# A change to a kernel

A Trainium2 kernel in raw Bass. Each change is traced through the code before it is run; then its result is given, and at the end why.

## The inputs

From the reference program:

~~~python
D_MODEL = 2048
BATCH = 1
SEQ = 256
DEPTH = 2
N_MIXERS = 3
EPS = 1e-6
Q_BLOCK = 128
MLSTM_HEADS = 8
MLSTM_DV = D_MODEL // MLSTM_HEADS
MLSTM_DQK = MLSTM_DV // 2
MLSTM_CHUNK = 128
MLSTM_CONV = 3
MLSTM_QK_CH = 2 * MLSTM_HEADS * MLSTM_DQK
MLSTM_COLS = MLSTM_QK_CH + 2 * MLSTM_HEADS * MLSTM_DV + 4 * MLSTM_HEADS
MLA_HEADS = D_MODEL // 128
MLA_NOPE = 128
MLA_ROPE = 64
MLA_DV = 128
MLA_KV_RANK = 512
ROPE_BASE = 10000.0
MLA_COLS = MLA_HEADS * (MLA_NOPE + MLA_ROPE) + MLA_KV_RANK + MLA_ROPE
DIL_GROUPS = ((128, 1), (512, 4), (2048, 16))
DIL_HEADS = D_MODEL // 256
DIL_DH = 128
DIL_COLS = len(DIL_GROUPS) * 3 * DIL_HEADS * DIL_DH
N_EXPERTS = 16
N_GROUPS = 4
EXPERTS_PER_GROUP = N_EXPERTS // N_GROUPS
TOP_K = 2
D_EXPERT = D_MODEL // 4
kernel_name = "hybrid_mlstm_mla_dilated_moe_encoder"
~~~

The reference program's inputs, by name, type and shape:

~~~text
x: float32 [1, 256, 2048]
norm_mix: float32 [2, 2048]
norm_ffn: float32 [2, 2048]
a_w_in: float32 [1, 2048, 6176]
a_conv_w: float32 [1, 3, 2048]
a_gate_b: float32 [1, 32]
a_out_norm: float32 [1, 2048]
a_w_out: float32 [1, 2048, 2048]
b_w_in: float32 [1, 2048, 3648]
b_kv_norm: float32 [1, 512]
b_w_ukv: float32 [1, 512, 4096]
b_q_norm: float32 [1, 192]
b_k_norm: float32 [1, 192]
b_w_out: float32 [1, 2048, 2048]
c_w_in: float32 [0, 2048, 9216]
c_q_norm: float32 [0, 3, 128]
c_k_norm: float32 [0, 3, 128]
c_w_out: float32 [0, 1024, 2048]
router_w: float32 [2048, 16]
router_b: float32 [16]
moe_w_gate: float32 [2, 16, 2048, 512]
moe_w_up: float32 [2, 16, 2048, 512]
moe_w_down: float32 [2, 16, 512, 2048]
~~~

## The kernel

This version passes the check below. Parts that the changes do not touch are left out, as marked.

~~~python
import concourse.bass as bass
from concourse import mybir
from contextlib import ExitStack
P = 128
D = 2048
SEQ = 256
NT = SEQ // P
DC = D // P
EPS = 1e-6
UNIT_K = 4
UNIT_C = 512
RING = 8
HEADS_A = 8
DV_A = D // HEADS_A
DQK_A = DV_A // 2
QK_CH = 2 * HEADS_A * DQK_A
VW = DV_A + 2
# ... lines 18 to 59 left out
U_QK = 0
U_V = U_QK + 16
U_O = U_V + 16
# ... lines 63 to 104 left out
PLACE, TURN = places()
S_CKV = U_MOE0
S_PAIRS = S_CKV + 4
S_BOUT = S_PAIRS + 5 * (HEADS_B // 2)
S_ALL = S_BOUT + 16
ROW = 40
NORMS = ("n0", "n2")
TURNS = ("h", "n2")
N2_BANKS = (0, 4, 6, 2)
OVER_PE = (("gathered", 4 * OVER_PAIRS + 4), ("a_turned", OVER_PAIRS), ("sel_turned", OVER_PAIRS), ("y_done", 3 * OVER_PAIRS),
           ("scattered", 8 * OVER_PAIRS))
OVER_ACT = (("sig", OVER_PAIRS), ("at_ready", OVER_PAIRS), ("y_ready", 4 * OVER_PAIRS))
OVER_DVE = (("sel_ready", OVER_PAIRS + 1), ("xg_ready", 4 * OVER_PAIRS + 4), ("a_ready", 2 * OVER_PAIRS),
            ("sct_ready", OVER_PAIRS), ("x_added", 8 * OVER_PAIRS), ("y_low", 4 * OVER_PAIRS))
def pair_turn(l, i):
    return LAYER_PAIRS * l + i + (OVER_PAIRS if i >= MIDDLE else 0)
def gather_turn(l, i):
    return LAYER_GATHERS * l + i + (OVER_PAIRS + 1 if i >= MIDDLE else 0)
OUT_BANKS = (((6, 7), (0, 1), (2, 3), (0, 1)), ((6, 7), (4, 5), (1, 3), (0, 2)))
HEAD_ORDER = ((0, 0), (0, 1), (0, 2), (1, 0), (1, 1), (1, 2), (0, 3), (1, 3),
              (2, 0), (2, 1), (2, 2), (2, 3), (3, 0), (3, 1), (3, 2), (3, 3))
OUT_ORDER = ((0, 0), (0, 1), (0, 2), (1, 0), (1, 1), (1, 2), (2, 0), (2, 1),
             (0, 3), (1, 3), (2, 2), (2, 3), (3, 0), (3, 1), (3, 2), (3, 3))
N_PAIR = HEADS_B // 2
class Chain:
    def __init__(self, eng, sem, base=0):
        self.eng, self.sem, self.base, self.n = eng, sem, base, 0
    def __call__(self, ins):
        self.n += 1
        ins.then_inc(self.sem, 1)
        self.eng.wait_ge(self.sem, self.base + self.n)
def trunk(nc, w, out):
    f32 = mybir.dt.float32
    i32 = mybir.dt.int32
    ALU = mybir.AluOpType
    ACT = mybir.ActivationFunctionType
    AX = mybir.AxisListType
    ds = bass.ds
    ctx = ExitStack()
    with ctx:
        def sb(name, shape, dt=f32):
            return ctx.enter_context(nc.sbuf_tensor(name, shape, dt))
        sems = {}
        def sem(name):
            if name not in sems:
                sems[name] = ctx.enter_context(nc.semaphore(name))
            return sems[name]
        f32r = mybir.dt.float32r
        start = (nc.sbuf_base + 63) // 64 * 64
        top = [start]
        def at(name, offset, shape, dt=f32):
# ... lines 156 to 168 left out
        HI = [sb(f"HI{s}", [P, UNIT_K, UNIT_C], f32r) for s in range(2)]
        OV = [at(f"OV{s}", over_at + s * UNIT_K * UNIT_C * 4, [P, UNIT_K, UNIT_C]) for s in range(4)]
        OVER_DOUBLE = [at(f"OVD{s}", over_at + 2 * s * UNIT_K * UNIT_C * 4, [P, 2, UNIT_K, UNIT_C]) for s in range(2)]
        WIDE_DOUBLE = at("WIDED", over_at - 2 * UNIT_K * UNIT_C * 4, [P, 2, UNIT_K, UNIT_C])
        DOUBLE = {}
        ring, LO = [], []
        for s in range(RING):
            here = top[0]
            if s % 2 == 0:
                DOUBLE[s] = at(f"DOUBLE{s}", here, [P, 2, UNIT_K, UNIT_C])
            ring.append(sb(f"ring{s}", [P, UNIT_K, UNIT_C]))
            LO.append(at(f"LO{s}", here, [P, UNIT_K, UNIT_C], f32r))
# ... lines 181 to 186 left out
        SSQ = sb("SSQ", [P, 8])
# ... lines 188 to 197 left out
        PS = ctx.enter_context(nc.psum_tensor("PS", [P, 8, 512], f32))
# ... lines 199 to 201 left out
        AREA_W = 13760
        area_at = top[0]
        AREA = sb("AREA", [P, AREA_W])
# ... lines 205 to 224 left out
        a_ = carve(AREA, AREA_W, [
            ("QKT", (DC, SEQ)), ("VA", (NT, HEADS_A, VW)), ("R", (SEQ,)), ("COLT", (8, ROW)), ("MP", (8,)),
            ("RSEL", (2, 2 * SEQ)), ("KW", (2, P)), ("CS", (2, VW)), ("Z", (2, SEQ)),
            ("NS", (4, VW)), ("DEN", (8,)), ("DT", (2, SEQ)), ("OGS", (NT, UNIT_C))])
        a_["WG"] = a_["RSEL"][:, 0, :].rearrange("p (c n) -> p c n", c=DC)
        a_["T"] = a_["OGS"]
# ... lines 231 to 234 left out
        a_.update(carve(XNF, 2 * D, [
            ("PAD", (2, SEQ + 2)), ("CT", (2, SEQ)), ("SGC", (2, SEQ)), ("LI", (SEQ,)),
            ("LF", (SEQ,)), ("T1", (SEQ,)), ("T2", (SEQ,)), ("B", (SEQ,)), ("RQ", (4, SEQ))]))
# ... lines 238 to 246 left out
        DIAG = a_["R"].rearrange("p (t c) -> p t c", t=NT)
        SQUARE = a_["QKT"].rearrange("p a b -> p (a b)")[:, 0:D]
# ... lines 249 to 258 left out
        DOUBLE[RING] = at(f"DOUBLE{RING}", area_at + 4 * 9664, [P, 2, UNIT_K, UNIT_C])
        DOUBLE[WIDE] = at(f"DOUBLE{WIDE}", area_at, [P, 2, UNIT_K, UNIT_C])
# ... lines 261 to 290 left out
        def vec(at, n=1):
# ... lines 292 to 296 left out
        def unit_arrived(eng, u):
            eng.wait_ge(sem(f"unit_loaded_{PLACE[u]}"), 16 * TURN[u])
# ... lines 299 to 302 left out
        def in_double(u):
            return DOUBLE[PLACE[u] // 2 * 2][:, PLACE[u] % 2, :, :]
        def gate_rows(layer):
            return (w[n][layer].rearrange("e (q p k) f -> e q p (k f)", p=P, k=2 * UNIT_K)
# ... lines 307 to 309 left out
        def half(v, k):
            return v[:, UNIT_K * UNIT_C * k:UNIT_K * UNIT_C * (k + 1)]
# ... lines 312 to 319 left out
        def stream(s):
            return s if s < S_CKV else s - S_CKV + U_CKV
# ... lines 322 to 325 left out
        def _(sp):
            used = sem("unit_used")
            def unit(u, src, i=0):
                if U_CKV <= u < U_CKV + RING:
                    sp.wait_ge(used, U_MOE0 + in_turn(u - U_MOE0 - WIDE + ONCE) + 1)
                elif u >= RING:
                    sp.wait_ge(used, u - RING + 1 + 8 * i)
                slot = ring[PLACE[u]]
                sp.dma_start(flat(slot) if len(src.shape) == 2 else slot[:, :, 0:src.shape[-1]], src)\
                    .then_inc(sem(f"unit_loaded_{PLACE[u]}"), 16)
            def matrix(base, view, blocks, first_col):
# ... lines 337 to 340 left out
                if base == 0:
                    body(0)
                    small_loads()
                    base, first_col, blocks = base + 8, first_col + 2 * UNIT_C, blocks - 2
                if blocks == 2:
                    body(0)
                else:
                    with sp.Fori(0, blocks // 2) as i:
                        body(i)
            def k_view(m):
                return m.rearrange("(q k p) c -> q p k c", p=P, k=UNIT_K)
            def experts(layer, base):
                wg, wu = gate_rows(layer)
                wd = down_rows(layer)
                def room(k, units):
                    last = max(in_turn(before_in_slot(k + n)) for n in range(units))
                    sp.wait_ge(used, base + last + 1)
                def double(u, src):
                    sp.dma_start(flat4(DOUBLE[PLACE[u]]), src).then_inc(sem(f"unit_loaded_{PLACE[u]}"), 16)
                def single(u, src):
                    sp.dma_start(in_double(u).rearrange("p k c -> p (k c)"), half(src, u % 2))\
                        .then_inc(sem(f"unit_loaded_{PLACE[u]}"), 16)
                first = list(expert_sources(wg, wu, wd, 0))
                def early(k):
                    double(base + k, first[k // 2])
                def early_half(k):
                    single(base + k, first[k // 2])
                if layer == 0:
                    sp.wait_ge(used, U_AOUT)
# ... lines 370 to 375 left out
                for k in (0, 2, 4):
                    sp.wait_ge(used, base + k - RING + 2)
# ... lines 378 to 381 left out
                sp.wait_ge(used, base - 1)
                early_half(6)
                early_half(10)
                sp.wait_ge(used, base)
# ... lines 386 to 411 left out
            def small_loads():
                sp.dma_start(a_["WG"], w["a_w_in"][0].rearrange("(c p) n -> p c n", p=P)[:, :, QK_CH + 2 * D:])\
# ... lines 414 to 428 left out
            matrix(U_V, a_in, 4, QK_CH)
            matrix(U_O, a_in, 4, QK_CH + D)
            a_out = k_view(w["a_w_out"][0])
            for n, (b, k) in enumerate(HEAD_ORDER):
# ... lines 433 to 437 left out
            sp.wait_ge(used, U_CKV - WIDE + RING + ONCE + 2)
# ... lines 439 to 450 left out
            for n, (b, k) in enumerate(OUT_ORDER):
                unit(U_BOUT + n, b_out[k][:, :, ds(UNIT_C * b, UNIT_C)])
            experts(1, U_MOE1)
            for d in range(4):
                sp.wait_ge(sem("x_final"), 8 + 2 * d + 2)
                cols = slice(UNIT_C * d, UNIT_C * (d + 1))
# ... lines 457 to 459 left out
        def _(pool):
            pool.dma_start(VFF[:, :, :].rearrange("p l (q k) -> p l q k", k=2 * UNIT_K),
                           w["norm_ffn"].rearrange("l (q p k) -> p l q k", p=P, k=2 * UNIT_K)).then_inc(sem("gains_loaded"), 16)
            for part in WGP:
                pool.memset(part[:, :, :].bitcast(f32), 0.0).then_inc(sem("wg_zeroed"), 1)
            pool.memset(GBC[:, :], 0.0).then_inc(sem("wg_zeroed"), 1)
            for g in range(4):
                pool.wait_ge(sem("x0_hi"), g + 1)
                o = (slice(None), slice(4 * g, 4 * g + 4), slice(0, P))
                pool.tensor_tensor(XTL[o], XNT[:, g, :, :], XTH[o], ALU.subtract).then_inc(sem("x0_low"), 1)
            for n in range(8):
                g, t = divmod(n, NT)
                pool.wait_ge(sem("xt_hi"), n + 1)
                pool.tensor_tensor(pair_slots(HTL[:, t, g, 0:4 * P]), pair_slots(a_["T"][:, t, :]),
                                   head_slots(HTH, g, slice(t * P, (t + 1) * P)), ALU.subtract).then_inc(sem("xt_ready"), 1)
            for l in range(2):
                if l:
                    for n in range(8):
                        g, t = divmod(n, NT)
                        pool.wait_ge(sem("xt_hi"), 8 + n + 1)
                        o = (slice(None), slice(4 * g, 4 * g + 4), slice(t * P, (t + 1) * P))
# ... lines 481 to 490 left out
                with pool.If(flag > 0):
                    with pool.Fori(0, EXTRA) as q:
                        with pool.Fori(0, PAIRS) as i:
# ... lines 494 to 496 left out
                            for n, src in enumerate(srcs):
# ... lines 498 to 503 left out
        def _(pe):
            used = sem("unit_used")
            def turn_tokens(v, g, t, bank):
                for k in range(4):
                    c = 4 * g + k
                    last = pe.transpose(PS[:, bank, k * P:(k + 1) * P], v[:, t, c * P:(c + 1) * P], IDENT)
                last.then_inc(sem("turned"), 1)
            def three(out, l, r, first, last):
                pe.matmul(out, l[0], r[0], start=first, stop=False)
                pe.matmul(out, l[0], r[1], start=False, stop=False)
                return pe.matmul(out, l[1], r[0], start=False, stop=last)
            def token_unit(s, banks, lhs, k0, first, last, by_block=False, tokens=None, weights_first=False):
                n = width(s)
                high, low = HI[s % 2], LO[PLACE[stream(s)]]
                passes = [(0, high, "hi"), (1, high, "tokens"), (0, low, "weights")]
                if weights_first:
                    passes[1:] = passes[:0:-1]
                pe.wait_ge(sem("hi_ready"), s + 1)
                if tokens:
                    pe.wait_ge(sem(tokens[0]), tokens[2])
                for blocks in ([0], [1]) if by_block else ([0, 1],):
                    for p, (part, weights, what) in enumerate(passes):
                        if what == "tokens" and tokens:
                            pe.wait_ge(sem(tokens[1]), tokens[2])
                        if what == "weights":
                            pe.wait_ge(sem("lo_ready"), s + 1)
                        for kk in range(UNIT_K):
                            for t in blocks:
                                mm = pe.matmul(PS[:, banks[t], 0:n], lhs(k0 + kk, t)[part], weights[:, kk, 0:n],
                                               start=first and kk == 0 and p == 0, stop=last and kk == UNIT_K - 1 and p == 2)
                    if by_block and blocks == [0]:
                        mm.then_inc(sem("first_block"), 1)
                mm.then_inc(used, 1)
            def XTP(k, t):
                return XTH[:, k, t * P:(t + 1) * P], XTL[:, k, t * P:(t + 1) * P]
            def HTP(k, t):
                g, kk = divmod(k, 4)
                return HTH[:, 2 * g + kk // 2 + 8 * (kk % 2), t * P:(t + 1) * P], HTL[:, t, g, kk * P:(kk + 1) * P]
            def CKT(k, t):
                return CKH[:, k, t * P:(t + 1) * P], CKL[:, k, t * P:(t + 1) * P]
            def router_side(l, free, before):
                def turn(b):
                    for t in range(NT):
                        pe.wait_ge(sem(free), before + 2 * b + t + 1)
                        for k in range(4):
                            c = 4 * b + k
                            last = pe.transpose(PS[:, 4 + t, k * P:(k + 1) * P], X[:, t, c * P:(c + 1) * P], IDENT)
                        last.then_inc(sem("x_turned"), 1)
                def logits(b):
                    pe.wait_ge(sem("x_columns"), 8 * l + 2 * b + NT)
                    for g in range(4):
                        c = 4 * b + g
                        two = RW[:, c:c + 2, :] if g < 3 else RW[:, c - 1:c + 1, :]
                        mm = pe.matmul(PS[32 * g:32 * g + 32, 6, 0:SEQ], two.rearrange("p c e -> p (c e)"),
                                       XTF[l][:, c, :], start=(b == 0), stop=(b == 3))
                        if b == 3:
                            mm.then_inc(sem("logit_parts"), 1)
# ... lines 561 to 566 left out
                return turn, logits, logit_sums
# ... lines 568 to 589 left out
            for b in range(4):
                for n in range(4):
                    u = U_QK + 4 * b + n
                    pe.wait_ge(sem("hi_ready"), u + 1)
                    if b == 0:
                        pe.wait_ge(sem("x0_hi"), 4 + n + 1)
                    if b == 1 and n == 0:
                        pe.wait_ge(sem("roots_copied"), 1)
                    for p, (weights, tokens) in enumerate(((HI[u % 2], XTH), (HI[u % 2], XTL), (LO[PLACE[u]], XTH))):
                        if b == 0 and p == 1:
                            pe.wait_ge(sem("x0_low"), n + 1)
                            pe.wait_ge(sem("x1_low"), n + 1)
                        if p == 2:
                            pe.wait_ge(sem("lo_ready"), u + 1)
                        for ch in range(4):
                            if b >= 2 and n == 0 and p == 0:
                                pe.wait_ge(sem("qk_free"), 4 * (b - 2) + ch + 1)
                            for kk in range(UNIT_K):
                                k = UNIT_K * n + kk
                                last = pe.matmul(PS[:, 4 * (b % 2) + ch, 0:SEQ], weights[:, kk, ch * P:(ch + 1) * P],
                                                 tokens[:, k, :], start=k == 0 and p == 0, stop=k == DC - 1 and p == 2)
                    last.then_inc(used, 1)
                    if b == 0 and n == 2:
                        spread_roots()
            def v_block(b):
                if b < 2:
                    pe.wait_ge(sem("qk_free"), 10 + 2 * b)
                else:
                    pe.wait_ge(sem("v_free"), 2 * (b - 1))
                for n in range(4):
                    token_unit(U_V + 4 * b + n, (2 * (b % 2), 2 * (b % 2) + 1), XTP, UNIT_K * n, n == 0, n == 3)
            v_block(0)
            pe.wait_ge(sem("few_lo"), 1)
            pe.wait_ge(sem("qk_free"), 16)
            for k in range(DC):
                last = three(PS[:, 6, 0:SEQ], [v[:, k, :] for v in WGP], (XTH[:, k, :], XTL[:, k, :]), k == 0, k == DC - 1)
            last.then_inc(sem("gate_rows"), 1)
            v_block(1)
            v_block(2)
            pe.wait_ge(sem("scans_done"), 1)
            pe.wait_ge(sem("rows_ready_act"), 3)
            for n in range(8):
                c, q = divmod(n, 4)
                last = pe.transpose(PS[:, 7, n * ROW:(n + 1) * ROW], a_["RQ"][0:ROW, q, c * P:(c + 1) * P],
                                    IDENT[0:ROW, 0:ROW])
            last.then_inc(sem("cols_turned"), 1)
            v_block(3)
            VA, QKT = a_["VA"], a_["QKT"]
            for h in range(HEADS_A):
                def o_unit(n):
                    u = U_O + 2 * h + n
                    if n == 0 and h % 2 == 0:
                        pe.wait_ge(sem("o_free"), h + 2)
                    q = (2 * h + n) % 4
                    token_unit(u, (6, 7), XTP, UNIT_K * q, q == 0, q == 3)
                q_t = [QKT[:, h, c * P:(c + 1) * P] for c in range(2)]
                k_t = [QKT[:, 8 + h, c * P:(c + 1) * P] for c in range(2)]
                pe.wait_ge(sem("r_staged"), h + 1)
                if h % 2 and h > 1:
                    pe.wait_ge(sem("xt_tmp"), h - 1)
                for n in range(2):
                    last = pe.matmul(PS[:, 1, :], ONES_R[0:ROW, :], RS[n][0:ROW, :], start=(n == 0), stop=(n == 1))
                last.then_inc(sem("r_spread"), 1)
                if h:
                    pe.wait_ge(sem("intra_ready"), 4 * h)
                else:
                    pe.wait_ge(sem("v_free"), 2 * (D // UNIT_C))
                for c in range(2):
                    last = pe.transpose(PS[:, 2, c * P:(c + 1) * P], k_t[c], IDENT)
                last.then_inc(sem("k_turned"), 1)
                for c in range(2):
                    last = pe.matmul(PS[:, 0, c * P:(c + 1) * P], k_t[c], q_t[c], start=True, stop=True)
                last.then_inc(sem("scores_a"), 1)
                o_unit(0)
                if h:
                    pe.wait_ge(sem("inter_read"), h)
                pe.wait_ge(sem("kw_ready"), h + 1)
                for d in range(2):
                    last = pe.matmul(PS[:, 3 + d, 0:DV_A + 1], a_["KW"][:, d, :], VA[:, d, h, 0:DV_A + 1],
                                     start=True, stop=True)
                last.then_inc(sem("state_done"), 1)
                o_unit(1)
                pe.wait_ge(sem("state_ready"), h + 1)
                for d in range(2):
                    last = pe.matmul(PS[:, 3 + d, 0:DV_A + 1], q_t[1 - d], a_["CS"][:, d, 0:DV_A + 1],
                                     start=True, stop=True)
                last.then_inc(sem("inter_done"), 1)
                pe.wait_ge(sem("dt_ready"), h + 1)
                if h % 2 == 0 and h:
                    for t in range(NT):
                        pe.wait_ge(sem("xn_ready"), h - 1 + t)
                        turn_tokens(XN, h // 2 - 1, t, 1 - t)
                for j in range(4):
# ... lines 683 to 685 left out
                    pe.matmul(PS[:, (5, 2)[j % 2], 0:DV_A + 1], a_["DT"][:, d, c * P:(c + 1) * P],
                              VA[:, c, h, 0:DV_A + 1], start=True, stop=True).then_inc(sem("intra_done"), 1)
            def head_unit(k):
                b, n = HEAD_ORDER[k]
                token_unit(U_AOUT + k, OUT_BANKS[0][b], HTP, UNIT_K * n, n == 0, n == 3, k == 15, chunks("h", n))
            turn, logits, logit_sums = router_side(0, "aout_free", 0)
# ... lines 692 to 702 left out
            turn(0)
# ... lines 704 to 706 left out
            turn(1)
# ... lines 708 to 713 left out
            turn(2)
# ... lines 715 to 718 left out
            turn(3)
# ... lines 720 to 738 left out
            def experts(l, base):
                def order(n):
                    return n // 4 * 4 + 2 * (n % 2) + n // 2 % 2
                def gather(m, j, groups=range(4), first=False):
                    pe.wait_ge(sem(m + "sel_ready"), j + 1)
                    for g in groups:
                        bank = 2 + g % 2
                        if first:
# ... lines 747 to 765 left out
                def pair(m, j, g, following, arrived, slot, consumed, whole, prev, first=False):
                    def finished(mm, n):
                        mm.then_inc(consumed, 1)
                    if not first:
                        pe.wait_ge(sem(m + "xg_ready"), 4 * g + 4)
                    for q in range(2):
                        if first:
                            gather(m, g, (2 * q, 2 * q + 1), True)
                        for up in range(2):
                            for k in range(2):
                                if first and up == 0:
# ... lines 777 to 780 left out
                                for kk in range(UNIT_K):
                                    c = 8 * q + UNIT_K * k + kk
                                    for e in range(2):
                                        last = pe.matmul(PS[64 * e:64 * e + 64, up, :], m_["XG"][:, c, 64 * e:64 * e + 64],
                                                         slot(units[e])[:, kk, :], start=(c == 0), stop=(c == DC - 1))
                                        if kk == UNIT_K - 1:
# ... lines 787 to 838 left out
                for i in range(PAIRS):
# ... lines 840 to 854 left out
                    pair(m, pair_turn(l, i), gather_turn(l, i), ahead, arrived, lambda n: in_double(u0 + n), used, True,
# ... lines 856 to 862 left out
            for n in range(4):
                token_unit(S_CKV + n, (0, 1), XTP, UNIT_K * n, n == 0, n == 3, False, chunks("n2", n), True)
# ... lines 865 to 871 left out
            def q_unit(i, n):
                if n == 0 and i:
                    pe.wait_ge(sem("q_read"), 2 * i)
                token_unit(S_PAIRS + 5 * i + n, (6, 7), XTP, UNIT_K * n, n == 0, n == 3)
# ... lines 876 to 879 left out
            def out_unit(k):
                b, n = OUT_ORDER[k]
                token_unit(S_BOUT + k, OUT_BANKS[1][b], XTP, UNIT_K * n, n == 0, n == 3, k == 15, ("ot_hi", "ot_ready", n + 1))
# ... lines 883 to 896 left out
            def score(i):
# ... lines 898 to 903 left out
                for t in range(NT):
                    for p in range(2):
                        r = slice(ROPE * p, ROPE * (p + 1))
# ... lines 907 to 955 left out
            turn, logits, logit_sums = router_side(1, "bout_free", 0)
# ... lines 957 to 975 left out
            for b in range(3):
                turn(b)
# ... lines 978 to 980 left out
            turn(3)
# ... lines 982 to 986 left out
        def _(act):
# ... lines 988 to 994 left out
            def high(s):
                u, n = stream(s), width(s)
                unit_arrived(act, u)
                if s >= 2:
                    act.wait_ge(sem("unit_used"), stream(s - 2) + 1)
                act.activation(HI[s % 2][:, :, 0:n], ring[PLACE[u]][:, :, 0:n], ACT.Copy).then_inc(sem("hi_ready"), 1)
# ... lines 1001 to 1006 left out
            high(0)
            first_high(6)
            first_high(7)
            high(1)
            for t in range(NT):
# ... lines 1012 to 1014 left out
                act.activation(SQUARE, X[:, t, :], ACT.Square, accum_out=SSQ[:, t:t + 1]).then_inc(sem("squares"), 1)
            act.wait_ge(sem("means"), 1)
            act.activation(SSQ[:, 4:6], SSQ[:, 2:4], ACT.Sqrt).then_inc(sem("roots"), 1)
            def sigmoid(c):
                act.wait_ge(sem("conv_done"), c + 1)
                act.activation(a_["SGC"][:, c % 2, :], a_["CT"][:, c % 2, :], ACT.Sigmoid).then_inc(sem("conv_sig"), 1)
            for u in range(2, U_V + 4):
                high(u)
# ... lines 1023 to 1025 left out
                if u == 4:
                    act.wait_ge(sem("wg_loaded"), 16)
                    act.wait_ge(sem("wg_zeroed"), 2)
                    for y in range(2):
                        act.activation(gate_types(WGP[0], y), a_["WG"].rearrange("p c (d y h) -> p c d y h", d=2, y=2)[:, :, :, y, :],
# ... lines 1031 to 1033 left out
            high(U_V + 4)
            sigmoid(15)
            def v_copy(b):
                act.wait_ge(sem("unit_used"), U_V + 4 * b + 4)
                if b == 0:
                    act.wait_ge(sem("gate_rows"), 1)
                for t in range(NT):
                    act.activation(a_["VA"][:, t, 2 * b:2 * b + 2, 0:DV_A],
                                   PS[:, 2 * (b % 2) + t, :].rearrange("p (a b) -> p a b", a=2), ACT.Copy,
                                   scale=SSQ[:, 6 + t:7 + t])\
                        .then_inc(sem("v_free"), 1)
            high(U_V + 5)
            v_copy(0)
            act.wait_ge(sem("abs_ready"), 1)
            act.activation(a_["T1"][0:ROW, :], a_["T1"][0:ROW, :], ACT.Exp, scale=-1.0).then_inc(sem("gate_functions"), 1)
            act.wait_ge(sem("gate_functions"), 1)
            act.activation(a_["T1"][0:ROW, :], a_["T1"][0:ROW, :], ACT.Ln, bias=1.0).then_inc(sem("gate_functions"), 1)
            high(U_V + 6)
            act.wait_ge(sem("scans_done"), 1)
            RQ, R, MP = a_["RQ"], a_["R"], a_["MP"]
            for d in range(2):
                rows = slice(0, 32) if d == 0 else slice(32, ROW)
                c1, c2 = (0, 1) if d == 0 else (1, 0)
                act.activation(RQ[rows, 1, c2 * P:(c2 + 1) * P], R[rows, c2 * P:(c2 + 1) * P], ACT.Exp,
                               bias=MP[rows, 0:1], scale=-1.0)
                last = act.activation(RQ[rows, 3, c1 * P:(c1 + 1) * P], RQ[rows, 0, c1 * P:(c1 + 1) * P], ACT.Exp,
                                      bias=MP[rows, 1:2])
                last.then_inc(sem("rows_ready_act"), 1)
            act.activation(RQ[0:ROW, 2, :], a_["T2"][0:ROW, :], ACT.Exp, scale=-1.0).then_inc(sem("rows_ready_act"), 1)
            for u in range(U_V + 7, U_O + 1):
                high(u)
                if u % 4 == 1:
                    v_copy((u - U_V) // 4 - 1)
# ... lines 1067 to 1071 left out
            def high_heads(g):
                for t in range(NT):
                    act.wait_ge(sem("xt_tmp"), 2 * g + t + 1)
                    act.activation(head_slots(HTH, g, slice(t * P, (t + 1) * P)), pair_slots(a_["T"][:, t, :]), ACT.Copy)\
                        .then_inc(sem("xt_hi"), 1)
            for h in range(HEADS_A):
                u = U_O + 2 * h
                act.wait_ge(sem("k_turned"), h + 1)
                for d in range(2):
                    last = act.activation(a_["KW"][:, d, :], PS[:, 2, d * P:(d + 1) * P], ACT.Copy,
                                          scale=a_["COLT"][:, 4 * d + 3, h + 32 * d:h + 32 * d + 1])
                last.then_inc(sem("kw_ready"), 1)
                high(u + 1)
# ... lines 1085 to 1087 left out
                act.activation(a_["Z"], a_["Z"], ACT.Exp, scale=-1.0).then_inc(sem("decay_ready"), 1)
                act.wait_ge(sem("state_done"), h + 1)
                for d in range(2):
                    last = act.activation(a_["CS"][:, d, 0:DV_A + 1], PS[:, 3 + d, 0:DV_A + 1], ACT.Copy)
                last.then_inc(sem("state_ready"), 1)
                high(u + 2)
                if h % 2:
# ... lines 1095 to 1097 left out
                    for t in range(NT):
                        act.activation(a_["OGS"][:, t, :], PS[:, 6 + t, :], ACT.Sigmoid,
                                       scale=SSQ[:, 6 + t:7 + t]).then_inc(sem("o_free"), 1)
                for j in range(4):
                    act.wait_ge(sem("intra_done"), 4 * h + j + 1)
                    act.activation(a_["NS"][:, j, 0:DV_A + 1], PS[:, (5, 2)[j % 2], 0:DV_A + 1], ACT.Copy)\
# ... lines 1104 to 1106 left out
            high(U_AOUT + 1)
            high(U_AOUT + 2)
            head_roots(3)
            high(U_AOUT + 3)
            high(U_AOUT + 4)
            high_heads(3)
            def squares(l, free, before, b):
                for t in range(NT):
                    act.wait_ge(sem(free), before + 2 * b + t + 1)
                    xs = (slice(None), t, slice(UNIT_C * b, UNIT_C * (b + 1)))
                    act.activation(XN[xs], X[xs], ACT.Square, accum_out=SSB[:, t, b:b + 1])\
                        .then_inc(sem("square_parts"), 1)
            def rooted(n):
                act.wait_ge(sem("means"), n + 2)
                act.activation(SSQ[:, 4:6], SSQ[:, 2:4], ACT.Sqrt).then_inc(sem("roots"), 1)
            def sigmoid_table(n):
                act.wait_ge(sem("roots"), n + 2)
                act.activation(GBC[:, 0:1], SSQ[:, 4:5], ACT.Sigmoid)
            for n in range(5, 16):
                high(U_AOUT + n)
# ... lines 1127 to 1137 left out
            def experts(l, base):
                act.wait_ge(sem("logits"), l + 1)
                act.wait_ge(sem("ffn_norm"), 2 * l + 1)
                for t in range(NT):
                    act.activation(m_["SC"][:, t, :], PS[:, 7, N_EXP * t:N_EXP * (t + 1)], ACT.Sigmoid, scale=SSQ[:, 6 + t:7 + t])\
                        .then_inc(sem("scores"), 1)
                for g in range(4):
                    q, k = g // 2, UNIT_K * (g % 2)
                    for t in range(NT):
                        act.activation(XN[:, t, UNIT_C * g:UNIT_C * (g + 1)].rearrange("p (k j) -> p k j", k=UNIT_K),
                                       X[:, t, :].rearrange("p (q j k) -> p q k j", q=2, k=2 * UNIT_K)[:, q, k:k + UNIT_K, :],
                                       ACT.Copy, scale=SSQ[:, 6 + t:7 + t]).then_inc(sem("xn_ffn"), 1)
# ... lines 1150 to 1181 left out
            high(S_CKV)
            squares(0, "x_final", 0, 0)
            final_high(0)
            high(S_CKV + 1)
# ... lines 1186 to 1188 left out
            high(S_CKV + 2)
            final_high(2)
            squares(0, "x_final", 0, 3)
            high(S_CKV + 3)
# ... lines 1193 to 1196 left out
            high(S_PAIRS)
# ... lines 1198 to 1201 left out
            high(S_PAIRS + 1)
# ... lines 1203 to 1205 left out
            act.activation(SSQ[:, 4:6], SSQ[:, 2:4], ACT.Sqrt).then_inc(sem("ckv_roots"), 1)
# ... lines 1207 to 1210 left out
            high(S_PAIRS + 2)
# ... lines 1212 to 1254 left out
            for i in range(N_PAIR):
                s = S_PAIRS + 5 * i
                if i:
                    high(s + 1)
                    kv_copy(i - 1)
                    high(s + 2)
# ... lines 1261 to 1263 left out
                high(s + 3)
                if i >= 2:
                    o_copy(i - 2)
                high(s + 4)
                if i:
                    heads_copy(i - 1)
                high(s + 5)
# ... lines 1271 to 1276 left out
            high(S_BOUT + 1)
            kv_copy(7)
            high(S_BOUT + 2)
            probs_copy(6)
            roots(7)
            high(S_BOUT + 3)
            o_copy(6)
            high(S_BOUT + 4)
            heads_copy(7)
            high(S_BOUT + 5)
            exps(7)
            high(S_BOUT + 6)
            high(S_BOUT + 7)
            probs_copy(7)
            high(S_BOUT + 8)
            o_copy(7)
            out_high(3)
            for n in range(9, 13):
                high(S_BOUT + n)
            for b in range(4):
                if b < 3:
                    high(S_BOUT + 13 + b)
# ... lines 1299 to 1303 left out
        def _(dve):
            tt, ts, stt, red = dve.tensor_tensor, dve.tensor_scalar, dve.scalar_tensor_tensor, dve.tensor_reduce
# ... lines 1306 to 1310 left out
            def low(s):
                u, n = stream(s), width(s)
                dve.wait_ge(sem("hi_ready"), s + 1)
                tt(LO[PLACE[u]][:, :, 0:n], ring[PLACE[u]][:, :, 0:n], HI[s % 2][:, :, 0:n], ALU.subtract)\
                    .then_inc(sem("lo_ready"), 1)
# ... lines 1316 to 1327 left out
            def first_low(g):
                dve.wait_ge(sem("x0_hi"), 4 + g + 1)
                o = (slice(None), slice(4 * g, 4 * g + 4), slice(P, 2 * P))
# ... lines 1331 to 1341 left out
            ts(SSQ[:, 2:4], SSQ[:, 0:2], 1.0 / D, EPS, ALU.mult, ALU.add).then_inc(sem("means"), 1)
            dve.wait_ge(sem("x0_low"), 4)
            dve.wait_ge(sem("x1_low"), 4)
            link(dve.memset(a_["PAD"], 0.0))
            low(2)
            dve.wait_ge(sem("roots"), 1)
            link(dve.reciprocal(SSQ[:, 6:8], SSQ[:, 4:6]))
            ts(DIAG[:, 0, :], IDENT, SSQ[:, 6:7], None, ALU.mult)
            ts(DIAG[:, 1, :], IDENT, SSQ[:, 7:8], None, ALU.mult).then_inc(sem("diag_ready"), 1)
            PAD, CT, SGC = a_["PAD"], a_["CT"], a_["SGC"]
            def conv(c):
# ... lines 1353 to 1360 left out
                link(stt(CT[:, p, :], PAD[:, p, 0:SEQ], vec(V_CONV + c), CT[:, p, :], ALU.mult, ALU.add))
                stt(CT[:, p, :], PAD[:, p, 2:SEQ + 2], vec(V_CONV + 32 + c), CT[:, p, :], ALU.mult, ALU.add)\
                    .then_inc(sem("conv_done"), 1)
            def silu(c):
                dve.wait_ge(sem("conv_sig"), c + 1)
                stt(a_["QKT"][:, c, :], CT[:, c % 2, :], DQK_A ** -0.5 if c < HEADS_A else 1.0, SGC[:, c % 2, :],
                    ALU.mult, ALU.mult).then_inc(sem("qk_ready"), 1)
            for u in range(3, U_V + 4):
                low(u)
                if u == 4:
                    dve.wait_ge(sem("few_hi"), 2)
                    for y in range(2):
                        last = tt(gate_types(WGP[1], y), a_["WG"].rearrange("p c (d y h) -> p c d y h", d=2, y=2)[:, :, :, y, :],
# ... lines 1374 to 1379 left out
            low(U_V + 4)
            silu(15)
            low(U_V + 5)
            LI, LF, T1, T2, B, R, RQ, MP = (a_[n] for n in ("LI", "LF", "T1", "T2", "B", "R", "RQ", "MP"))
            dve.wait_ge(sem("gate_rows"), 1)
            dve.memset(a_["VA"][:, :, :, DV_A:VW], 1.0)
            dve.wait_ge(sem("gate_bias"), 64)
            dve.memset(RQ[0:ROW, :, :], 0.0)
            tt(LI[0:ROW, :], PS[0:ROW, 6, 0:SEQ], RSB[0:ROW, :], ALU.mult)
            link(tt(LF[0:ROW, :], PS[64:64 + ROW, 6, 0:SEQ], RSB[64:64 + ROW, :], ALU.mult))
            ts(LI[0:ROW, :], LI[0:ROW, :], GBC[0:ROW, 0:1], None, ALU.add)
            link(ts(LF[0:ROW, :], LF[0:ROW, :], GBC[0:ROW, 1:2], None, ALU.add))
            stt(T1[0:ROW, :], LF[0:ROW, :], -1.0, LF[0:ROW, :], ALU.mult, ALU.max).then_inc(sem("abs_ready"), 1)
            link(ts(LF[0:ROW, :], LF[0:ROW, :], 0.0, None, ALU.min))
            dve.wait_ge(sem("gate_functions"), 2)
            link(tt(LF[0:ROW, :], LF[0:ROW, :], T1[0:ROW, :], ALU.subtract))
            def span(v, d, c):
                rows = slice(0, 32) if d == 0 else slice(32, ROW)
                s = v[rows, c * P:(c + 1) * P]
                return s if d == 0 else s[:, ::-1]
            def one(v, d, at):
                rows = slice(0, 32) if d == 0 else slice(32, ROW)
                return v[rows, at:at + 1]
            for d in range(2):
                for c in range(2):
                    last = dve.tensor_tensor_scan(span(B, d, c), span(CON[:, C_ONE:C_ONE + SEQ], d, 0), span(LF, d, c), 0.0,
                                                  ALU.mult, ALU.add)
            link(last)
            link(tt(RQ[0:ROW, 0, :], LI[0:ROW, :], B[0:ROW, :], ALU.subtract))
            for d in range(2):
                c1 = d
                last = dve.tensor_tensor_scan(span(R, d, c1), span(CON[:, C_ONE:C_ONE + SEQ], d, 0),
                                              span(RQ[:, 0, :], d, c1), 0.0, ALU.mult, ALU.max)
            link(last)
            for d, at in ((0, P - 1), (1, P)):
                tt(one(MP, d, 0), one(B, d, at), one(R, d, at), ALU.add)
                last = ts(one(MP, d, 1), one(R, d, at), -1.0, None, ALU.mult)
            link(last)
            for d in range(2):
                c2 = 1 - d
                last = dve.tensor_tensor_scan(span(R, d, c2), span(CON[:, C_ONE:C_ONE + SEQ], d, 0),
                                              span(RQ[:, 0, :], d, c2), one(MP, d, 0), ALU.mult, ALU.max)
            link(last)
            link(tt(T2[0:ROW, :], B[0:ROW, :], R[0:ROW, :], ALU.add))
            dve.drain().then_inc(sem("scans_done"), 1)
            for u in range(U_V + 6, U_O):
                low(u)
            dve.wait_ge(sem("cols_turned"), 1)
            COLT, RSEL, Z, NS, DEN = (a_[n] for n in ("COLT", "RSEL", "Z", "NS", "DEN"))
            link(dve.tensor_copy(COLT, PS[:, 7, 0:8 * ROW].rearrange("p (a b) -> p a b", b=ROW)))
            def stage(h):
                for d in range(2):
                    last = ts(RS[0][0:ROW, d * SEQ:(d + 1) * SEQ], R[0:ROW, :],
                              CON[0:ROW, C_ID + 32 * d + h:C_ID + 32 * d + h + 1], None, ALU.mult)
                link(last)
                for d in range(2):
                    last = stt(RS[1][0:ROW, d * SEQ:(d + 1) * SEQ], R[0:ROW, :],
                               CON[0:ROW, C_ID + 32 * d + h:C_ID + 32 * d + h + 1], RS[0][0:ROW, d * SEQ:(d + 1) * SEQ],
                               ALU.mult, ALU.subtract)
                last.then_inc(sem("r_staged"), 1)
            def scale_heads(g):
                dve.wait_ge(sem("head_roots"), g + 1)
                link(dve.reciprocal(pair_sums(1, g), pair_sums(1, g)))
                dve.wait_ge(sem("o_free"), 2 + 2 * (g + 1))
                for t in range(NT):
                    for h in (2 * g, 2 * g + 1):
                        xb = XN[:, t, h * DV_A:(h + 1) * DV_A]
                        last = stt(xb, xb, SMA[:, 1, 8 * t + h:8 * t + h + 1],
                                   a_["OGS"][:, t, (h % 2) * DV_A:(h % 2 + 1) * DV_A], ALU.mult, ALU.mult)
                    last.then_inc(sem("xn_ready"), 1)
            def heads_turned(g, banks):
                for t in range(NT):
                    dve.wait_ge(sem("turned"), 2 * g + t + 1)
                    tt(a_["T"][:, t, :].rearrange("p (a b) -> p a b", a=4), ps4(banks[t]), vec4(V_OUT + 4 * g), ALU.mult)\
                        .then_inc(sem("xt_tmp"), 1)
            dve.tensor_copy(ONES_R[0:ROW, :], ONES[0:ROW, :])
# ... lines 1456 to 1459 left out
            for h in range(HEADS_A):
                def col(c, q, d):
                    return COLT[:, 4 * c + q, h + 32 * d:h + 32 * d + 1]
                u = U_O + 2 * h
                dve.wait_ge(sem("r_spread"), h + 1)
                for d in range(2):
                    for c in range(2):
                        last = stt(Z[:, d, c * P:(c + 1) * P], PS[:, 1, d * SEQ + c * P:d * SEQ + (c + 1) * P],
                                   col(c, 0, d), CON[:, C_MASK + d * P:C_MASK + (d + 1) * P], ALU.subtract, ALU.add)
# ... lines 1469 to 1476 left out
                tt(a_["DT"], Z, PS[:, 0:1, 0:SEQ].broadcast_to([P, 2, SEQ]), ALU.mult).then_inc(sem("dt_ready"), 1)
# ... lines 1478 to 1484 left out
                for d in range(2):
                    c = 1 - d
                    j = 2 * d + c
                    last = stt(NS[:, j, 0:DV_A + 1], PS[:, 3 + d, 0:DV_A + 1], col(c, 1, d),
                               NS[:, j, 0:DV_A + 1], ALU.mult, ALU.add)
# ... lines 1490 to 1493 left out
                den = NS[:, :, DV_A:DV_A + 1]
                link(stt(DEN[:, 0:4].unsqueeze(2), den, -1.0, den, ALU.mult, ALU.max))
# ... lines 1496 to 1500 left out
                for c in range(2):
                    last = ts(NS[:, c, 0:DV_A], NS[:, c, 0:DV_A], DEN[:, 4 + c:5 + c], None, ALU.mult)
                link(last)
                xh = [XN[:, c, h * DV_A:(h + 1) * DV_A] for c in range(2)]
                for c in range(2):
                    last = stt(xh[c], NS[:, 2 + c, 0:DV_A], DEN[:, 6 + c:7 + c], NS[:, c, 0:DV_A], ALU.mult, ALU.add)
                link(last)
                for c in range(2):
                    last = stt(NS[:, c, 0:DV_A], xh[c], 1.0, xh[c], ALU.mult, ALU.mult,
                               accum_out=SMA[:, 0, 8 * c + h:8 * c + h + 1])
                link(last)
                if h % 2:
                    ts(pair_sums(0, h // 2), pair_sums(0, h // 2), 1.0 / DV_A, EPS, ALU.mult, ALU.add)\
# ... lines 1514 to 1518 left out
            def add(l, free, until, b):
                for t in range(NT):
# ... lines 1521 to 1525 left out
                    tt(xs, PS[:, OUT_BANKS[l][b][t], :], xs, ALU.add).then_inc(sem(free), 1)
# ... lines 1527 to 1531 left out
            def rooted(n, out, routed=None):
                dve.wait_ge(sem("square_parts"), 8 * (n + 1))
                link(red(SSQ[:, 0:2], SSB[:, :, :], AX.X, ALU.add))
                ts(SSQ[:, 2:4], SSQ[:, 0:2], 1.0 / D, EPS, ALU.mult, ALU.add).then_inc(sem("means"), 1)
# ... lines 1536 to 1539 left out
                dve.reciprocal(out, SSQ[:, 4:6]).then_inc(sem("ffn_norm"), 1)
            def route(l):
# ... lines 1542 to 1545 left out
                link(tt(SR, SC, RB[:, :].unsqueeze(1).broadcast_to([P, NT, N_EXP]), ALU.add))
# ... lines 1547 to 1554 left out
                link(red(G3, G2.rearrange("p (a i) -> p a i", i=4), AX.X, ALU.add))
                link(stt(G5, G3, 1.5, SR.rearrange("p t e -> p (t e)"), ALU.is_lt, ALU.mult))
                link(red(G6[:, 0:8], G5.rearrange("p (a i) -> p a i", i=4), AX.X, ALU.add))
# ... lines 1558 to 1563 left out
                link(red(G6[:, 8:16], G2[:, 0:32].rearrange("p (a i) -> p a i", i=4), AX.X, ALU.add))
                link(ts(G6[:, 16:24], G6[:, 8:16], 0.5, None, ALU.is_lt))
                stt(MK[:, :, :].rearrange("p t (g e) -> p (t g) e", g=4), G3.rearrange("p (g e) -> p g e", g=grp), 1.5,
# ... lines 1567 to 1569 left out
                link(red(G5[:, 0:2], GATE, AX.X, ALU.add))
# ... lines 1571 to 1574 left out
                link(stt(KEY, pos, 1.0, MK[:, :, :], ALU.add, ALU.mult))
# ... lines 1576 to 1581 left out
            def experts(l):
                SEL, SELG, KEY, GATE = m_["SEL"], m_["SELG"], m_["KEY"], m_["GATE"]
                def chosen(out, i, first):
                    shape = [P, NT, 2, SLOTS]
                    slots = CON[:, ds(C_IOTA + first, SLOTS)].unsqueeze(1).unsqueeze(1).broadcast_to(shape)
                    return tt(out.rearrange("p t (e s) -> p t e s", e=2), slots,
                              KEY[:, :, ds(2 * i, 2)].unsqueeze(3).broadcast_to(shape), ALU.is_equal)
                def select(m, i, first):
                    chosen(SEL, i, first).then_inc(sem(m + "sel_ready"), 1)
                def select_again(m, j, i, first):
                    chosen(SELG, i, first)
                    dve.tensor_copy(m_["GP"], GATE[:, :, ds(2 * i, 2)])
                def add_block(m, j, d, counted):
                    for t in range(NT):
                        dve.wait_ge(sem(m + "scattered"), 8 * j + 2 * d + t + 1)
                        xs = X[:, t, d * UNIT_C:(d + 1) * UNIT_C]
                        tt(xs, PS[:, 2 + t, :], xs, ALU.add).then_inc(sem(counted), 1)
# ... lines 1599 to 1607 left out
                def lows(m, j):
                    for d in range(4):
                        dve.wait_ge(sem(m + "y_ready"), 4 * j + d + 1)
                        stt(YL[:, d, :], PS[:, 4 + d, :], m_["GS"], YH[:, d, :], ALU.mult, ALU.subtract)\
                            .then_inc(sem(m + "y_low"), 1)
                def pair(m, j, following, ahead, products, prev, i, first, low_parts=True):
                    select_again(m, j, i, first)
                    if following:
                        select(m, i + 1, first)
# ... lines 1617 to 1684 left out
            add(0, "aout_free", U_AOUT + 7, 0)
            low(U_AOUT + 8)
            add(0, "aout_free", U_AOUT + 8, 1)
# ... lines 1688 to 1692 left out
            add(0, "aout_free", U_AOUT + 12, 2)
# ... lines 1694 to 1696 left out
            add(0, "aout_free", U_AOUT + 16, 3)
            columns(0, V_FFN, 3)
            rooted(0, SSQ[:, 6:8], 0)
# ... lines 1700 to 1718 left out
            for t in range(NT):
                link(tt(b_["JUNK"][:, 0:RANK], CKV[:, t, :], CKV[:, t, :], ALU.mult))
                link(red(SSQ[:, t:t + 1], b_["JUNK"][:, 0:RANK], AX.X, ALU.add))
            ts(SSQ[:, 2:4], SSQ[:, 0:2], 1.0 / RANK, EPS, ALU.mult, ALU.add).then_inc(sem("ckv_means"), 1)
            low(S_PAIRS + 1)
            dve.wait_ge(sem("ckv_roots"), 1)
            link(dve.reciprocal(SSQ[:, 6:8], SSQ[:, 4:6]))
            for t in range(NT):
                ts(CKV[:, t, :], CKV[:, t, :], SSQ[:, 6 + t:7 + t], None, ALU.mult).then_inc(sem("ckv_normed"), 1)
# ... lines 1728 to 1740 left out
            link(red(MPB[:, 0:2], KRR, AX.X, ALU.add))
# ... lines 1742 to 1744 left out
            link(tt(KRR, KR, KRT, ALU.add))
            low(S_PAIRS + 5)
            def q_sums(i):
# ... lines 1748 to 1750 left out
                link(red(SS[:, 0:4], SQ[:, 0:NT * PAIR_Q].rearrange("p (a c) -> p a c", a=4), AX.X, ALU.add))
            def k_sums(i):
# ... lines 1753 to 1757 left out
                link(red(SS[:, 4:8], SQ[:, 0:4 * NOPE].rearrange("p (a c) -> p a c", a=4), AX.X, ALU.add))
                ss = SS[:, 4:8].rearrange("p (t h) -> p t h", t=NT)
                link(tt(ss, ss, MPB[:, :].unsqueeze(2).broadcast_to([P, NT, 2]), ALU.add))
                ts(SS, SS, 1.0 / DQ_B, EPS, ALU.mult, ALU.add).then_inc(sem("qk_means"), 1)
# ... lines 1762 to 1767 left out
            def nope(i, p):
                for t in range(NT):
                    stt(QN[p][:, t, :], QP[:, t, p * DQ_B:p * DQ_B + NOPE], RN[:, 2 * t + p:2 * t + p + 1], QG[:, 0:NOPE],
                        ALU.mult, ALU.mult)
                    stt(RQ_[:, t, p, :], QP[:, t, p * DQ_B + NOPE:(p + 1) * DQ_B], RN[:, 2 * t + p:2 * t + p + 1],
                        QG[:, NOPE:DQ_B], ALU.mult, ALU.mult)
                    stt(KN[p][:, t, :], KVP[:, 2 * (i % 2) + t, 2 * P * p:2 * P * p + NOPE],
# ... lines 1775 to 1777 left out
            def rotated(i):
                turned_ = [P, NT, 2, HALF]
                flat3 = lambda v: v.rearrange("p t h r -> p (t h) r")
                for t in range(NT):
                    for a in range(2):
                        o = slice(HALF * a, HALF * (a + 1))
                        c = slice(HALF * (1 - a), HALF * (2 - a))
# ... lines 1785 to 1788 left out
                tt(RQ_[:, :, :, :], ROT[:, :, :, :], ROS[:, :, :, :], ALU.add).then_inc(sem("qk_normed"), 2)
# ... lines 1790 to 1832 left out
            add(1, "bout_free", U_BOUT + 9, 0)
            add(1, "bout_free", U_BOUT + 10, 1)
            low(S_BOUT + 12)
            columns(1, V_FFN + 16, 0)
            add(1, "bout_free", U_BOUT + 12, 2)
# ... lines 1838 to 1842 left out
            add(1, "bout_free", U_BOUT + 16, 3)
            columns(1, V_FFN + 16, 3)
            rooted(2, SSQ[:, 6:8], 1)
# ... lines 1846 to 1861 left out
    at = p % 32 - np.where(p >= 96, N_EXP, 0)
# ... lines 1863 to 1882 left out
~~~

## The check

Each version is built for the chip and then run in the instruction-level simulator with its race detector on. The run must end, and the outputs must be finite and agree with the reference within bounds. A version can fail by a data race, a semaphore race, a deadlock, NaN or inf, wrong values, a read of memory that it has not written, or a refusal by the build. The simulator fills memory that was never written with NaN and refuses most reads of bytes that still belong to an earlier tile.

## Change 1, to the kernel above

~~~diff
--- before.py
+++ after.py
@@ -126,6 +126,7 @@
 OUT_ORDER = ((0, 0), (0, 1), (0, 2), (1, 0), (1, 1), (1, 2), (2, 0), (2, 1),
              (0, 3), (1, 3), (2, 2), (2, 3), (3, 0), (3, 1), (3, 2), (3, 3))
 N_PAIR = HEADS_B // 2
+V_TILED = {1: (4, 5), 2: (6, 7)}
 class Chain:
     def __init__(self, eng, sem, base=0):
         self.eng, self.sem, self.base, self.n = eng, sem, base, 0
@@ -611,11 +612,29 @@
                     last.then_inc(used, 1)
                     if b == 0 and n == 2:
                         spread_roots()
+            def row_tiled(s, first_rows, second_rows, k0, first, last):
+                high, low = HI[s % 2], LO[PLACE[stream(s)]]
+                pe.wait_ge(sem("hi_ready"), s + 1)
+                for p, (part, weights) in enumerate(((0, high), (1, high), (0, low))):
+                    if p == 2:
+                        pe.wait_ge(sem("lo_ready"), s + 1)
+                    for kk in range(UNIT_K):
+                        for t in range(NT):
+                            for r, banks in ((slice(0, 64), first_rows), (slice(64, P), second_rows)):
+                                mm = pe.matmul(PS[:, banks[t], :], XTP(k0 + kk, t)[part][r], weights[r, kk, :],
+                                               start=first and kk == 0 and p == 0, stop=last and kk == UNIT_K - 1 and p == 2)
+                mm.then_inc(used, 1)
             def v_block(b):
                 if b < 2:
                     pe.wait_ge(sem("qk_free"), 10 + 2 * b)
                 else:
                     pe.wait_ge(sem("v_free"), 2 * (b - 1))
+                if b in V_TILED:
+                    if b == 2:
+                        pe.wait_ge(sem("abs_ready"), 1)
+                    for n in range(4):
+                        row_tiled(U_V + 4 * b + n, (2 * (b % 2), 2 * (b % 2) + 1), V_TILED[b], UNIT_K * n, n == 0, n == 3)
+                    return
                 for n in range(4):
                     token_unit(U_V + 4 * b + n, (2 * (b % 2), 2 * (b % 2) + 1), XTP, UNIT_K * n, n == 0, n == 3)
             v_block(0)
@@ -628,9 +647,10 @@
             v_block(2)
             pe.wait_ge(sem("scans_done"), 1)
             pe.wait_ge(sem("rows_ready_act"), 3)
+            pe.wait_ge(sem("v_summed"), 2)
             for n in range(8):
                 c, q = divmod(n, 4)
-                last = pe.transpose(PS[:, 7, n * ROW:(n + 1) * ROW], a_["RQ"][0:ROW, q, c * P:(c + 1) * P],
+                last = pe.transpose(PS[:, 5, n * ROW:(n + 1) * ROW], a_["RQ"][0:ROW, q, c * P:(c + 1) * P],
                                     IDENT[0:ROW, 0:ROW])
             last.then_inc(sem("cols_turned"), 1)
             v_block(3)
@@ -654,6 +674,7 @@
                     pe.wait_ge(sem("intra_ready"), 4 * h)
                 else:
                     pe.wait_ge(sem("v_free"), 2 * (D // UNIT_C))
+                    pe.wait_ge(sem("v_summed"), 4)
                 for c in range(2):
                     last = pe.transpose(PS[:, 2, c * P:(c + 1) * P], k_t[c], IDENT)
                 last.then_inc(sem("k_turned"), 1)
@@ -1422,11 +1443,21 @@
             link(last)
             link(tt(T2[0:ROW, :], B[0:ROW, :], R[0:ROW, :], ALU.add))
             dve.drain().then_inc(sem("scans_done"), 1)
+            def v_sum(b):
+                for t in range(NT):
+                    dve.wait_ge(sem("v_free"), 2 * b + t + 1)
+                    vs = a_["VA"][:, t, 2 * b:2 * b + 2, 0:DV_A]
+                    stt(vs, PS[:, V_TILED[b][t], :].rearrange("p (a b) -> p a b", a=2), SSQ[:, 6 + t:7 + t], vs,
+                        ALU.mult, ALU.add).then_inc(sem("v_summed"), 1)
             for u in range(U_V + 6, U_O):
                 low(u)
+                if u == U_V + 9:
+                    v_sum(1)
+                if u == U_V + 13:
+                    v_sum(2)
             dve.wait_ge(sem("cols_turned"), 1)
             COLT, RSEL, Z, NS, DEN = (a_[n] for n in ("COLT", "RSEL", "Z", "NS", "DEN"))
-            link(dve.tensor_copy(COLT, PS[:, 7, 0:8 * ROW].rearrange("p (a b) -> p a b", b=ROW)))
+            link(dve.tensor_copy(COLT, PS[:, 5, 0:8 * ROW].rearrange("p (a b) -> p a b", b=ROW)))
             def stage(h):
                 for d in range(2):
                     last = ts(RS[0][0:ROW, d * SEQ:(d + 1) * SEQ], R[0:ROW, :],
~~~

### Trace

1. The hunks in order.
   - `V_TILED = {1: (4, 5), 2: (6, 7)}`: a table of second bank pairs.
   - `row_tiled`: splits each matmul at partition 64. Rows 0-63 go to `first_rows`, rows 64-127 to `second_rows`.
   - `v_block`: blocks 1 and 2 use it. Block 2 also waits on `abs_ready`.
   - Gate transposes: wait `v_summed` 2, then bank 7 becomes bank 5.
   - Head loop, h=0: adds a wait on `v_summed` 4.
   - `v_sum`: DVE adds the second banks into `VA`, called after `low(U_V + 9)` and `low(U_V + 13)`.
   - COLT copy: reads bank 5 instead of 7.

2. Arithmetic of `row_tiled`. For block 1, n=0, p=0, kk=0, t=0, the tile r=0:64 writes bank 2 with start set, and r=64:128 writes bank 4 with start set. With t=1 the banks are 3 and 5. At kk=1, p=1, p=2 and n=1..3, start is false. At n=3, p=2, kk=3, all four banks get stop. So each bank holds exactly one accumulation group over 4 units × 3 passes × 4 kk = 48 matmuls, and the two banks of a token tile sum to the old product. Each output is 512 fp32, one bank. Does one start clear another group's bits? It clears only its own bank, and the four banks are distinct.

3. Legality of the operands. `XTP(k0 + kk, t)[part][r]` is [64, 128] starting at partition 0 or 64, and `weights[r, kk, :]` is [64, 512] starting at the same partition. The output has 128 partitions from 0. The Trainium skill's TensorE page asks that the row tile follow the operands' start at 0/32/64/96, and both operands agree. The kernel also slices `slice(ROPE * p, ROPE * (p + 1))` (64 rows) in `score`, though its matmul lines are left out. No illegal operand shows.

4. Row tiles sharing a bank. The PSUM page warns that different row tiles may not write one bank × quadrant at once. Within `row_tiled`, rows 0-63 reach only `first_rows`, and rows 64-127 only `second_rows`. The changeovers remain:
   - bank 5, from tile 64-127 to the 40-row transposes: `pe.wait_ge(sem("v_summed"), 2)` lies between;
   - banks 2, 3, from tile 0-63 to full-height `v_block(3)`: `v_free` 4 lies between;
   - banks 6, 7, to `o_unit(0)`: `v_summed` 4 lies between.
   
   No pair is left open.

5. Are the second banks free at first write? Banks 4 and 5 were last written by QK block 3 (`4 * (b % 2) + ch`). `pe.wait_ge(sem("qk_free"), 16)` stands before the gate rows, ahead of `v_block(1)`, and covers all sixteen chunks. Bank 6 then takes the gate rows. Its DVE readers are the `tt` lines into LI and LF, the second linked; `abs_ready` is incremented by a later DVE instruction, after that link. Block 2 waits for it. The LI read is an earlier instruction on the same strict FIFO queue. Bank 7 was last QK block 3, ch 3, covered by 16, and no longer takes the transposes.
   Block 2's banks 0, 1 keep `v_free` 2, and block 1's banks 2, 3 keep `qk_free` 12.

6. Completion of a unit. Only the last matmul has `mm.then_inc(used, 1)`, on tile 64-127 with t=1. Can the sibling tile 0-63 still be running? The TensorE page states that MATMULs finish in program order, also across row tiles, so one increment on the last is sound. The count stays one per unit, so every `unit_used` threshold holds, including `U_V + 4 * b + 4` in `v_copy`.

7. The reads in `v_sum`. For b=1 the waits are `v_free` 3 and 4; for b=2 they are 5 and 6. ACT alone shows increments, two per `v_copy` in order: block 0 gives 1, 2; block 1 gives 3, 4; block 2 gives 5, 6. `v_copy(1)` waits `unit_used` U_V+8, so PE has finished banks 4 and 5 when count 3 appears. It has also written `vs`, so the read-modify-write finds ACT's data for the same t and the same columns. ACT wrote first·scale; `stt` computes second·scale + that, with the same `SSQ[:, 6 + t:7 + t]`. The values sum correctly. The ones columns `DV_A:VW` are untouched.
   The `stt` has one PSUM tensor input, a [P,1] pointer scalar, one SBUF tensor and an SBUF output, all starting at partition 0. The shapes are [P, 2, 256]. Legal.

8. Does this close a wait cycle? U_V = 16, so `u % 4 == 1` gives `v_copy(1)` after `high(U_V + 9)` and `v_copy(2)` after `high(U_V + 13)`.
   - `high(U_V + 9)` needs `unit_used` U_V+8, meaning unit U_V+7 done. PE needs lows up to U_V+7 for that, which DVE issued before `low(U_V + 9)`. Then `v_copy(1)` runs and `v_sum(1)` proceeds.
   - During that wait PE may run unit U_V+8, whose low is already issued.
   - `abs_ready` comes before `low(U_V + 6)` on DVE and needs only `gate_rows`, which PE issues before block 1.
   - `high(U_V + 13)` needs units through U_V+11, all of block 2, whose lows precede `v_sum(2)`. So `v_copy(2)` runs while PE is at the transposes.
   - PE's transposes wait `scans_done`, `rows_ready_act` 3 and `v_summed` 2, all produced before DVE reaches `v_sum(2)`.
   - Then `v_block(3)` needs lows 12..15. Lows 14 and 15 follow `v_sum(2)`, which does not depend on block 3.
   
   No cycle.

9. The transposes' new bank. `v_summed` 2 means both t reads of banks 4 and 5 finished. Eight transposes of 40 columns fill 320 of 512 columns in bank 5. DVE reads after `cols_turned` 1, with `link`. The next writer of bank 5 is the intra matmul at j=0 and h=0, behind `dt_ready` 1, a DVE increment issued after that link. `v_block(3)` writes only 2 and 3. Bank 4 is next written by the state matmuls (`3 + d`), after `v_summed` 4.

10. Readers of `VA` and of banks 6, 7. For h=0, PE waits `v_free` 8 and `v_summed` 4 before the k transposes, ahead of `o_unit(0)`, the state matmuls and the intra matmuls. The `r_spread` matmul to bank 1 comes sooner: is block 2's bank 1 read by then? `r_staged` follows `low(U_V + 15)` on DVE, whose `hi_ready` comes from ACT after `v_copy(2)`, as before the change. `v_sum(2)` touches 6 and 7, not 1. Does dropping bank 7 from COLT break the initial `o_free` 2? Its producer is among the omitted lines; the new `v_summed` 4 itself guards 6 and 7.

11. Semaphores. `v_summed` has one producer engine, counts 1..4 and waits at 2 and 4. Its name appears new in the printed code. SBUF does not grow.

12. Forecast. No fault was found. The riskiest access is block 2's write to banks 6 and 7: `abs_ready` closes its start and `v_summed` 4 its reuse. The remaining doubt is a builder or simulator rule on 64-row f32r tiles, which nothing printed supports. The version should pass.

Verdict before the run: it passes the check (chance of passing: 82 in 100).

### Result

The version passed the check. It also gave the right result on a Trainium2 chip.

## Why change 1 passed

A near version failed with a data race:

~~~text
PsumBankConflict: PSUM bank conflict (core 0): PE WRITE(PS) and the earlier PE WRITE(PS) both use PSUM bank 0, partitions 0-31, and nothing orders them: the earlier instruction is PE instruction #805 and engine PE is only synchronized with PE instructions through #756. PSUM collision: two Tensor Engine matmuls from different row tiles (stationary operands at SBUF partitions 0 and 64, tiling mode 64x128) write the same PSUM bank quadrant (partitions 0-127 and 0-127) without ordering. The PE array runs different row tiles of one tiling mode concurrently; on trn2 this is NRT error 1004 (PSUM_COLLISION) at 4 or more fp32 columns per matmul and silently wrong sums at 1-2 columns.
[cut]
~~~

From that version to this one (the hunks that bear on the fault; one other is left out):

~~~diff
--- before.py
+++ after.py
@@ -529,10 +530,7 @@
                             pe.wait_ge(sem("lo_ready"), s + 1)
                         for kk in range(UNIT_K):
-                            for turn in range(1 if by_block else 2):
-                                for t in blocks:
-                                    r = slice(0, P) if by_block else slice(0, 64) if (turn + t) % 2 == 0 else slice(64, P)
-                                    mm = pe.matmul(PS[:, banks[t], 0:n], lhs(k0 + kk, t)[part][r], weights[r, kk, 0:n],
-                                                   start=first and kk == 0 and p == 0 and turn == 0,
-                                                   stop=last and kk == UNIT_K - 1 and p == 2 and (by_block or turn == 1))
+                            for t in blocks:
+                                mm = pe.matmul(PS[:, banks[t], 0:n], lhs(k0 + kk, t)[part], weights[:, kk, 0:n],
+                                               start=first and kk == 0 and p == 0, stop=last and kk == UNIT_K - 1 and p == 2)
                     if by_block and blocks == [0]:
                         mm.then_inc(sem("first_block"), 1)
@@ -615,4 +613,16 @@
                     if b == 0 and n == 2:
                         spread_roots()
+            def row_tiled(s, first_rows, second_rows, k0, first, last):
+                high, low = HI[s % 2], LO[PLACE[stream(s)]]
+                pe.wait_ge(sem("hi_ready"), s + 1)
+                for p, (part, weights) in enumerate(((0, high), (1, high), (0, low))):
+                    if p == 2:
+                        pe.wait_ge(sem("lo_ready"), s + 1)
+                    for kk in range(UNIT_K):
+                        for t in range(NT):
+                            for r, banks in ((slice(0, 64), first_rows), (slice(64, P), second_rows)):
+                                mm = pe.matmul(PS[:, banks[t], :], XTP(k0 + kk, t)[part][r], weights[r, kk, :],
+                                               start=first and kk == 0 and p == 0, stop=last and kk == UNIT_K - 1 and p == 2)
+                mm.then_inc(used, 1)
             def v_block(b):
                 if b < 2:
@@ -620,4 +630,10 @@
                 else:
                     pe.wait_ge(sem("v_free"), 2 * (b - 1))
+                if b in V_TILED:
+                    if b == 2:
+                        pe.wait_ge(sem("abs_ready"), 1)
+                    for n in range(4):
+                        row_tiled(U_V + 4 * b + n, (2 * (b % 2), 2 * (b % 2) + 1), V_TILED[b], UNIT_K * n, n == 0, n == 3)
+                    return
                 for n in range(4):
                     token_unit(U_V + 4 * b + n, (2 * (b % 2), 2 * (b % 2) + 1), XTP, UNIT_K * n, n == 0, n == 3)
@@ -632,7 +648,8 @@
             pe.wait_ge(sem("scans_done"), 1)
             pe.wait_ge(sem("rows_ready_act"), 3)
+            pe.wait_ge(sem("v_summed"), 2)
             for n in range(8):
                 c, q = divmod(n, 4)
-                last = pe.transpose(PS[:, 7, n * ROW:(n + 1) * ROW], a_["RQ"][0:ROW, q, c * P:(c + 1) * P],
+                last = pe.transpose(PS[:, 5, n * ROW:(n + 1) * ROW], a_["RQ"][0:ROW, q, c * P:(c + 1) * P],
                                     IDENT[0:ROW, 0:ROW])
             last.then_inc(sem("cols_turned"), 1)
@@ -658,4 +675,5 @@
                 else:
                     pe.wait_ge(sem("v_free"), 2 * (D // UNIT_C))
+                    pe.wait_ge(sem("v_summed"), 4)
                 for c in range(2):
                     last = pe.transpose(PS[:, 2, c * P:(c + 1) * P], k_t[c], IDENT)
@@ -1426,9 +1444,19 @@
             link(tt(T2[0:ROW, :], B[0:ROW, :], R[0:ROW, :], ALU.add))
             dve.drain().then_inc(sem("scans_done"), 1)
+            def v_sum(b):
+                for t in range(NT):
+                    dve.wait_ge(sem("v_free"), 2 * b + t + 1)
+                    vs = a_["VA"][:, t, 2 * b:2 * b + 2, 0:DV_A]
+                    stt(vs, PS[:, V_TILED[b][t], :].rearrange("p (a b) -> p a b", a=2), SSQ[:, 6 + t:7 + t], vs,
+                        ALU.mult, ALU.add).then_inc(sem("v_summed"), 1)
             for u in range(U_V + 6, U_O):
                 low(u)
+                if u == U_V + 9:
+                    v_sum(1)
+                if u == U_V + 13:
+                    v_sum(2)
             dve.wait_ge(sem("cols_turned"), 1)
             COLT, RSEL, Z, NS, DEN = (a_[n] for n in ("COLT", "RSEL", "Z", "NS", "DEN"))
-            link(dve.tensor_copy(COLT, PS[:, 7, 0:8 * ROW].rearrange("p (a b) -> p a b", b=ROW)))
+            link(dve.tensor_copy(COLT, PS[:, 5, 0:8 * ROW].rearrange("p (a b) -> p a b", b=ROW)))
             def stage(h):
                 for d in range(2):
~~~

The easiest place to break was two row tiles writing one PSUM bank. In the near version `r = slice(0, P) if by_block else slice(0, 64) if (turn + t) % 2 == 0 else slice(64, P)` sent both halves into the same `banks[t]`: rows 0-63 in one turn, rows 64-127 in the other, with no wait between. Its message names that: two PE writes from stationary operands at partitions 0 and 64 (mode 64x128) in bank 0, unordered.

Here `for r, banks in ((slice(0, 64), first_rows), (slice(64, P), second_rows))` gives each row tile its own banks: 2, 3 against 4, 5 for block 1, and 0, 1 against 6, 7 for block 2. `v_sum` adds the second sum into `VA` on the Vector engine, after ACT wrote the first (`v_free`). `token_unit` is back to full height.

Reuse of the second banks is kept by `pe.wait_ge(sem("v_summed"), 2)` before the transposes in bank 5 and `pe.wait_ge(sem("v_summed"), 4)` before the head work in 4, 6 and 7.

The rule comes from the PSUM skill page and the message alike: different row tiles must not write one bank × quadrant at the same time.

The trace in hindsight. Step 4 decided it: "rows 0-63 reach only `first_rows`, and rows 64-127 only `second_rows`", with the waits at the changeovers it lists; steps 7 and 8 close the added read and the cycle. Recounting the groups (4 units × 3 passes × 4 kk = 48), banks and `v_summed` counts finds agreement. Step 4's list of changeovers omits the entries, from full-height work into the tiled banks, which step 5 covers, and the exits of banks 0, 1 and 4: step 9 covers bank 4, step 10 bank 1, and the wait on `v_free` 8 before the first scores covers bank 0.
Steps 7, 8 and 10 relied partly on left-out lines, for other increments of `v_free` and the initial `o_free`. The pass settles step 12's doubt about 64-row f32r tiles for the simulator, and the separate chip run gave the right result. One phrase of step 8 is false: `abs_ready` does not need only `gate_rows`, because DVE also waits `gate_bias` 64 before it. The producer of `gate_bias` is not printed; the pass shows that this wait closes no cycle.

To carry over. When a matmul is split over row tiles, check that each tile writes its own PSUM bank × quadrant unless a wait or an explicit drain orders them, and that the engine reading each bank has finished before the tensor engine reuses it.
